# A change to a kernel

A Trainium2 kernel in Tile. Each change is traced through the code before it is run; then its result is given, and at the end why.

## The inputs

From the reference program:

~~~python
D_MODEL = 1024
BATCH = 1
SEQ = 256
DEPTH = 2
N_A_LAYERS = DEPTH // 2
N_B_LAYERS = DEPTH - N_A_LAYERS
MEM_TOKENS = 256
D_FF = 2816
HEAD_DIM = 64
MEM_HEADS = 4
MEM_WIDTH = MEM_HEADS * HEAD_DIM
MLSTM_HEADS = 4
MLSTM_HEAD_DIM = 192
MLSTM_WIDTH = MLSTM_HEADS * MLSTM_HEAD_DIM
MLSTM_CHUNK = 128
CONV_WIDTH = 4
DILATED_GROUPS = ((128, 1), (512, 4), (2048, 16))
HEADS_PER_GROUP = 4
N_DIL_HEADS = HEADS_PER_GROUP * len(DILATED_GROUPS)
DIL_WIDTH = N_DIL_HEADS * HEAD_DIM
A_IN_WIDTH = 4 * MLSTM_WIDTH + 2 * MLSTM_HEADS + MEM_WIDTH
B_IN_WIDTH = DIL_WIDTH + MEM_WIDTH
NUM_BUCKETS = 32
MAX_DISTANCE = 2048
RMS_EPS = 1e-6
NEG_INF = -1e30
ATTN_SCALE = HEAD_DIM ** -0.5
kernel_name = 'yoco_mlstm_dilated_macaron_hybrid'
_drawn_inputs = setup_inputs
def setup_inputs(seed: int = 0) -> dict:
    key = jax.random.key(seed)
    ks = iter(jax.random.split(key, 40))
    nrm = lambda shape, scale: jax.random.normal(next(ks), shape, jnp.float32) * scale
    gain = lambda shape: 1.0 + nrm(shape, 0.02)
    D, F = D_MODEL, D_FF
    return {
        'x': nrm((BATCH, SEQ, D), 1.0),
        'mem': nrm((BATCH, MEM_TOKENS, D), 1.0),
        'ffn1_norm': gain((DEPTH, D)),
        'ffn1_w_gate': nrm((DEPTH, D, F), D ** -0.5),
        'ffn1_w_up': nrm((DEPTH, D, F), D ** -0.5),
        'ffn1_w_down': nrm((DEPTH, F, D), F ** -0.5),
        'ffn2_norm': gain((DEPTH, D)),
        'ffn2_w_gate': nrm((DEPTH, D, F), D ** -0.5),
        'ffn2_w_up': nrm((DEPTH, D, F), D ** -0.5),
        'ffn2_w_down': nrm((DEPTH, F, D), F ** -0.5),
        'mix_norm': gain((DEPTH, D)),
        'mem_norm': gain((DEPTH, D)),
        'w_mem_kv': nrm((DEPTH, D, 2 * MEM_WIDTH), D ** -0.5),
        'mem_q_norm': gain((DEPTH, HEAD_DIM)),
        'mem_k_norm': gain((DEPTH, HEAD_DIM)),
        'a_w_in': nrm((N_A_LAYERS, D, A_IN_WIDTH), D ** -0.5),
        'a_conv': nrm((N_A_LAYERS, CONV_WIDTH, 2 * MLSTM_WIDTH), CONV_WIDTH ** -0.5),
        'a_gate_bias': jnp.concatenate([nrm((N_A_LAYERS, MLSTM_HEADS), 0.1),
                                        3.0 + nrm((N_A_LAYERS, MLSTM_HEADS), 0.5)], axis=-1),
        'a_h_norm': gain((N_A_LAYERS, MLSTM_HEADS, MLSTM_HEAD_DIM)),
        'a_w_out': nrm((N_A_LAYERS, MLSTM_WIDTH + MEM_WIDTH, D), (MLSTM_WIDTH + MEM_WIDTH) ** -0.5),
        'b_w_q': nrm((N_B_LAYERS, D, B_IN_WIDTH), D ** -0.5),
        'b_q_norm': gain((N_B_LAYERS, HEAD_DIM)),
        'b_w_out': nrm((N_B_LAYERS, DIL_WIDTH + MEM_WIDTH, D), (DIL_WIDTH + MEM_WIDTH) ** -0.5),
        'kv_norm': gain((D,)),
        'w_kv': nrm((D, 2 * DIL_WIDTH), D ** -0.5),
        'kv_k_norm': gain((HEAD_DIM,)),
        'rel_bias': nrm((NUM_BUCKETS, N_DIL_HEADS), 0.3),
    }
def setup_inputs(seed=0):
    import zlib
    import numpy as np
    out = dict(_drawn_inputs(seed))
    spreads = {}
    factors = {'ffn1_norm': 4.447,
     'ffn2_norm': 5.416,
     'mix_norm': 3.933,
     'mem_norm': 8.0,
     'mem_q_norm': 8.0,
     'mem_k_norm': 8.0,
     'a_h_norm': 6.461,
     'b_q_norm': 8.0,
     'kv_norm': 8.0,
     'kv_k_norm': 8.0,
     'rel_bias': 2.822}
    for name, (base, spread) in spreads.items():
        noise = np.random.default_rng([zlib.crc32(name.encode()), seed]).standard_normal(out[name].shape)
        drawn = base * np.exp(spread * noise) if base else spread * noise
        out[name] = __import__('jax').numpy.asarray(drawn.astype(out[name].dtype))
    for name, factor in factors.items():
        out[name] = (out[name] * factor).astype(out[name].dtype)
    return out
~~~

## The kernel

This version passes the check below. Parts that the changes do not touch are left out, as marked.

~~~python
from contextlib import ExitStack
import numpy as np
import concourse.bass as bass
import concourse.tile as tile
from concourse import mybir
F32 = mybir.dt.float32
F32R = mybir.dt.float32r
BF16 = mybir.dt.bfloat16
AF = mybir.ActivationFunctionType
ALU = mybir.AluOpType
AX = mybir.AxisListType
PSUM = bass.MemoryType.PSUM
DRAM = bass.MemoryType.DRAM
P = 128
D = 1024
NK = D // P
# ... lines 17 to 21 left out
DK = 192
MW = 768
# ... lines 24 to 33 left out
def turned(layer, which, b):
    return b < NB - 1 and ((layer, which) != (0, 1) or b > 1)
# ... lines 36 to 53 left out
PARTS = (("a", 0), ("b", 1), ("c", 3), ("d", 2))
# ... lines 55 to 57 left out
NEEDS = {1: "ab", 5: "c", 6: "", 2: "d", 7: "", 4: "", 3: ""}
FOLDED = {("kv",): 3, ("gu", 1, 1): 4, ("bq",): 5, ("mkv", 0): 7, ("mkv", 1): 8}
A_ORDER = (6, 7, 0, 1, 2, 3, 4, 5)
# ... lines 61 to 79 left out
def _stream():
    units = []
    def proj(key, name, index, cols, each):
        k = 0
        while k < NK:
            n = min(each, NK - k)
            width = n * sum(b - a for _, a, b in cols)
            units.append((key + (k,), (name, index, cols, k, n), width))
# ... lines 88 to 91 left out
    def single(key, name, index, lo, hi, kper):
        proj(key, None, index, ((name, lo, hi),), kper)
# ... lines 94 to 99 left out
    def ffn(layer, which):
        g, u, d = (f"ffn{which}_w_{s}" for s in ("gate", "up", "down"))
# ... lines 102 to 104 left out
        def dn(b):
            for c in range(2):
                rows = "turned" if turned(layer, which, b) else None
                units.append((("dn", layer, which, b, c), (d, layer, rows, 2 * b + c, 1), D))
        def st(b, m):
            for k in (0, 2):
                parts = tuple((layer, which, b, i, k) for n, i in PARTS if n in NEEDS[m])
                units.append((("st", layer, which, b, m, k), ("parts", layer, parts, k, 2), 1024))
        plan, left = _plan(layer, which)
        for step in plan:
            if step[0] == "memory":
                memory(MEMORY[layer, which, last])
            elif step[0] == "pre":
                c = next(order)
                units.append((("pre", c), ("b_w_out", 0, None, c, 1), D))
            else:
                last = step[1]
                {"gu": gu, "dn": dn, "st": st}[step[0]](*step[1:])
        gu(NB - 1)
        for b in left + [NB - 1]:
# ... lines 125 to 134 stand in the diff
        single(("kv", b), "w_kv", None, b * 512, (b + 1) * 512, 2)
    ffn(1, 1)
    for b in range(2):
        single(("bq", b), "b_q", None, b * 512, (b + 1) * 512, 2)
    rest = list(order)
    for c in B_ORDER:
        units.append((("bo", c), ("b_w_out", 0, None, c, 1) if c in rest else None, D))
    ffn(1, 2)
    return units
def _shared(units):
    parts = dict.fromkeys(p for _, src, _ in units if src and src[0] == "parts" for p in src[2])
    return [((layer, which, b, i, k),
             (None, layer, tuple((f"ffn{which}_w_{s}", (b + i % 2) * FB, (b + i % 2 + 1) * FB)
                                 for s in ("gate", "up")), k + i // 2 * 4, 2), 1024)
            for layer, which, b, i, k in parts]
def _pack(units, w):
    parts = []
    for _, src, _ in units + _shared(units):
        if src is None or src[0] == "parts":
            continue
        name, index, cols, k, n = src
        if cols is None or cols == "turned":
# ... lines 157 to 160 left out
            parts.append(a.reshape(-1))
            continue
        pieces = []
        for cname, lo, hi in cols:
            a = w[cname][index] if index is not None else w[cname]
            pieces.append(a[k * P:(k + n) * P, lo:hi].reshape(n, P, hi - lo))
        parts.append(np.concatenate(pieces, axis=2).transpose(1, 0, 2).reshape(-1))
    return np.concatenate(parts)
def _bucket(dist):
    max_exact = 16
    d_f = np.maximum(dist, 1).astype(np.float32)
    large = max_exact + (np.log(d_f / np.float32(max_exact)) / np.float32(np.log(2048 / max_exact))
                         * np.float32(16)).astype(np.int32)
    large = np.minimum(large, 31)
    return np.where(dist < max_exact, dist, large)
# ... lines 176 to 186 left out
    return np.concatenate([ident, tri, ones, hot, mask], axis=1)
# ... lines 188 to 192 left out
class _Model:
# ... lines 194 to 203 left out
        self.slots = {}
# ... lines 205 to 211 left out
        lo = ap.offset % a[0][0] if a[0][0] else ap.offset
# ... lines 213 to 219 left out
    def ready(self, ap, write=False, engine=None):
        name, lo, hi = self.span(ap)
        base, marks = self.marks.get(name, (0.0, ()))
# ... lines 223 to 225 left out
    def lag(self, before, engine, written=True):
# ... lines 227 to 229 left out
    def mark(self, ap, t, write, engine):
        name, lo, hi = self.span(ap)
        if name not in self.marks:
            return
        base, marks = self.marks[name]
        marks = [m for m in marks if not (lo <= m[0] and m[1] <= hi and m[2] <= t and write >= m[3])]
        self.marks[name] = (base, marks + [(lo, hi, t, write, engine)])
    def tile(self, key, bufs, t, bank=False):
        held = self.slots.setdefault(key, [])
        base = 0.0
        if len(held) >= bufs:
            old = held.pop(0)
            b, marks = self.marks.pop(old, (0.0, ()))
            base = max([b] + [m[2] + 0.2 for m in marks])
        held.append(t.tensor.name)
        if bank:
            self.banks.add(t.tensor.name)
        self.marks[t.tensor.name] = (base, [])
    def free(self, key, bufs):
        held = self.slots.get(key, [])
# ... lines 250 to 253 left out
    def product(self, columns, cycles, rows, outs, ins):
        window = 10.24 / 3
        at = max([self.ready(a, False, "tensor") for a in ins] +
# ... lines 257 to 264 left out
    def run(self, engine, cost, outs, ins, delay=0.0):
        at = max([self.ready(a, False, engine) for a in ins] +
# ... lines 267 to 325 left out
        self.model, self.pool, self.bufs = model, pool, bufs
        self.bank = space == PSUM
    def tile(self, shape, dtype, tag=None, bufs=None, name=None):
        kw = {k: v for k, v in (("tag", tag), ("bufs", bufs)) if v is not None}
        t = self.pool.tile(shape, dtype, name=name, **kw)
        self.model.tile((id(self), tag or name), bufs or self.bufs, t[:], self.bank)
        return t
# ... lines 333 to 336 left out
FREE = "free"
class _Chain:
    def __init__(self, steps, ready):
        self.steps, self.ready = steps, ready
        self.done, self.busy, self.free = False, False, False
class _Kernel:
# ... lines 343 to 349 left out
        self.offset = []
        off = 0
        for _, src, width in stored:
            self.offset.append(off)
            off += P * width if src and src[0] != "parts" else 0
        self.tiles = {}
# ... lines 356 to 360 left out
        self.raw = {}
        self.stored, self.slots, self.made, self.partp = {}, {}, {}, None
# ... lines 363 to 367 left out
        def pool(name, bufs=1, **kw):
# ... lines 369 to 376 left out
        self.work = pool("work", 2)
        self.mm = pool("mm", 2, space=PSUM)
        self.tp = pool("tp", 2, space=PSUM)
        self.acc = pool("acc", 4, space=PSUM)
        self.dram = pool("dram", space=DRAM)
        self.banks = {"tp": self.tp, "acc": self.acc}
        self.held = {"tp": 0, "acc": 0}
    def pool(self, ctx, name, bufs=1, **kw):
# ... lines 385 to 389 left out
    def spawn(self, steps):
        c = _Chain(steps, self.now)
        self.side.append(c)
        return c
# ... lines 394 to 423 left out
    def finish(self, *chains):
        for c in chains:
            while c is not None and not c.done:
                e = self.earliest() if not self.nested else c
                self.step(c if c.ready <= e.ready else e)
    def wait(self, *chains):
        for c in chains:
            while not c.done:
                self.model.latest = max(self.model.latest, c.ready + 0.01)
                yield
# ... lines 434 to 463 left out
        tiles = []
        for _ in range(n):
            tiles.append((yield from self.psum("acc", shape, name, True)))
# ... lines 467 to 470 left out
    def leaving(self, chain):
        def steps():
            yield from self.wait(chain)
            self.leave("tp")
        self.spawn(steps())
    def load_unit(self):
        i, self.loaded = self.loaded, self.loaded + 1
        src, width = self.units[i][1:]
        if src is None or src[0] == "parts":
            return
        raw = self.rawp.tile([P, 1024], F32, tag="raw", name=f"raw{i}")
# ... lines 482 to 485 left out
        self.raw[i] = raw
    def begin_parts(self, layer, which, plan, pool):
        self.partp, self.slots = pool, {}
# ... lines 489 to 493 left out
    def part_ready(self):
# ... lines 495 to 501 left out
        chains = [self.made.get(c) for c in self.before_part()]
        if not all(c is not None and c.done for c in chains):
            return False
        first = next(m for m in NEEDS if n in NEEDS[m])
        return self.index[("st",) + self.pairs[p] + (first, k)] <= self.next + SOON or \
            self.model.clock["sync"] < self.now + LEAD
    def next_part(self):
        p, n, i, k = self.todo.pop(0)
        pair = self.pairs[p]
        pool, tag = (self.work, "mem") if n == "a" and pair[:2] != (0, 1) else (self.partp, f"p{n}{k}")
        t = pool.tile([P, 1024], F32, tag=tag, name=f"p{n}{k}")
        self.slots[pair, n, k] = t
# ... lines 514 to 517 left out
    def remade(self, pair, m, k):
        a, b, c, d = (self.slots.get((pair, n, k)) for n in "abcd")
        if m in (2, 6):
            yield from self.wait(self.made[pair, 5, k])
# ... lines 522 to 526 left out
    def parts(self, i):
        n = self.units[i][2]
        return [slice(0, n // 2), slice(n // 2, n)] if i < 2 else [slice(0, n)]
    def emit_unit(self):
        i, self.next = self.next, self.next + 1
        key, src, width = self.units[i]
        hi = self.ring.tile([P, 1024], F32R, tag="hi", name=f"hi{i}")
        lo = self.ring.tile([P, 1024], F32R, tag="lo", name=f"lo{i}")
# ... lines 535 to 539 left out
        def steps(raw):
# ... lines 541 to 546 left out
            if src[0] == "parts" and SLOTS[key[4]][1]:
                yield from self.wait(self.made[key[1:4], SLOTS[key[4]][1], key[5]])
# ... lines 549 to 554 left out
            else:
                chunks = [(slice(j * each, (j + 1) * each), self.gains[gain][:, k + j:k + j + 1])
# ... lines 557 to 592 left out
        self.tiles[i] = (hi, lo, c)
# ... lines 594 to 614 left out
        key = self.units[i][0]
        raw = self.slots.get((key[1:4], SLOTS[key[4]][0], key[5])) if key[0] == "st" else self.raw.get(i)
# ... lines 617 to 625 left out
        at = max(model.ready(raw[:, :self.units[i][2]]),
                 model.free((id(self.ring), "hi"), RING), model.free((id(self.ring), "lo"), RING))
# ... lines 628 to 635 left out
        hi, lo, chain = self.tiles[i]
# ... lines 637 to 651 left out
    def transpose(self, out, in_, ident):
        self.pe.transpose(out, in_, ident)
        self.model.product(2 * P, 2 * P, P, [out], [in_])
    def mm3(self, ps, x, w, start, stop, more=False):
# ... lines 656 to 683 left out
    def transposed(self, src, hi, lo, chunks, gain=None):
        nc = self.nc
        ps = yield from self.psum("tp", [P, 4, P], "tps")
# ... lines 687 to 705 left out
        lo = self.keep.tile([P, NK, P], F32R, tag=f"xl{t}", name=f"xl{t}")
        return hi, lo
    def norm(self, t, h, gain, later):
        if h == 0:
            self.xT[t] = self.xt_tiles(t)
        else:
            yield from self.wait(self.normed[t][0])
# ... lines 713 to 722 left out
                self.rstd[t] = self.tiny.tile([P, 1], F32, tag=f"rstd{t}", bufs=2, name="rstd")
# ... lines 724 to 762 left out
    def freed_bank(self, *chains):
        for c in chains:
            while not c.free:
                e = self.earliest()
                self.step(c if c.ready <= e.ready else e)
# ... lines 768 to 780 left out
    def block(self, x, key, n, kper, after):
        b = self.bank
        self.bank = 1 - b
        ps = self.bank_of(b, str(key[0]))
        self.project(ps[:, :n], x, key, n, kper)
        self.holder[b] = self.spawn(after(ps))
        self.tick()
        return self.holder[b]
# ... lines 789 to 833 left out
    def ffn(self, layer, which, after, memory=None):
        with ExitStack() as ctx:
            self.ffn_in(layer, which, after, memory, self.pool(ctx, f"ffn{layer}{which}"))
    def ffn_in(self, layer, which, after, memory, fp):
        nc = self.nc
        acc, chains, hT, blocks, made = [], {}, {}, {}, {}
# ... lines 840 to 850 left out
        def activated(ps, t, out, last=False):
            yield from self.wait(self.stats[t])
            rstd = self.rstd[t]
            sil = self.work.tile([P, FB], F32, tag="ta", bufs=4, name="sil")
# ... lines 855 to 860 left out
        def hidden(b, t):
            def steps(ps):
                h = self.work.tile([P, FB], F32, tag="ta", bufs=4, name="h")
                yield from activated(ps, t, h, (b, t) == (NB - 1, 1))
                tp = yield from self.psum("tp", [P, 512], "tph")
                for c in range(2):
                    self.transpose(tp[:, c * P:(c + 1) * P], h[:, c * P:(c + 1) * P], self.ident)
                yield
                yield from room(b, t)
                hh, hl = (fp.tile([P, 512], F32R, tag=tag, bufs=4, name=tag)[:, :FB] for tag in ("hh", "hl"))
                yield from self.split(hh, hl, tp[:, :FB])
                self.leave("tp")
                hT[b, t] = [tuple(a[:, c * P:(c + 1) * P] for a in (hh, hl)) for c in range(2)]
            return steps
        def hidden_blocks(b, t):
            def steps(ps):
                h = self.work.tile([P, FB], F32, tag="ta", bufs=4, name="h")
                yield from activated(ps, t, h)
                if b not in blocks:
                    yield from self.vacant(fp, "hb", HB)
                    yield from held_by(turning, HB)
                if b not in blocks:
                    blocks[b] = fp.tile([P, 4, 2, 2, 32], F32, tag="hb", bufs=HB, name="hb")
                nc.vector.transpose(blocks[b][:, :, :, t, :].rearrange("p j c t -> p c j t"),
                                    h.rearrange("p (c j e) -> p c j e", c=2, j=4))
            return steps
        def placed(b, before):
            yield from self.wait(*before)
# ... lines 889 to 911 left out
        def steps(b):
            return hidden_blocks if turned(layer, which, b) else hidden
        def gu(b, t):
            follow(b, t, self.block(t, ("gu", layer, which, b), 512, 2, steps(b)(b, t)))
        def add(t, f, a):
            nc.vector.scalar_tensor_tensor(self.x[t][:, f], a, 0.5, self.x[t][:, f],
                                           ALU.mult, ALU.add)
        def dn(b, t):
            if len(acc) == t:
                self.freed_bank(*[made[t, i] for i in range(2)])
                acc.append([self.acc.tile([P, 512], F32, tag="acc", name=f"acc{t}{h}")
                            for h in range(2)])
            self.finish(chains.pop((b, t)))
            parts = hT.pop((b, t))
# ... lines 926 to 928 left out
            groups = [(slice(h * 512, (h + 1) * 512), acc[t][h], b == 0, last) for h in range(2)]
# ... lines 930 to 951 left out
        def sums():
            yield from self.wait(*self.normed[0], *self.normed[1])
# ... lines 954 to 967 left out
            part = [xs[i // 2][:, i % 2 * 4:i % 2 * 4 + 4, :] for i in range(4)]
# ... lines 969 to 982 left out
        def seventh(b, m):
            self.finish(chains["sums"])
            s, bank = seven.setdefault(b, {}), None
            first = m in (1, 5, 6)
            if m == 6:
                self.held["tp"] += 1
                s[m] = None, self.tp.tile([P, 512], F32, tag="tp", name="gups")
# ... lines 990 to 1010 left out
            def total(before, out, a, c, tag=None):
                def steps():
                    yield from self.wait(*[s[n] for n in before])
                    if tag:
                        s[out] = self.work.tile([P, 512], F32, tag=tag, name=out)
                    nc.vector.tensor_tensor(s[out], a, s[c], ALU.add)
# ... lines 1017 to 1022 left out
            def halved(before, a, *which):
                def steps():
                    if before:
                        yield from self.wait(s[before])
                        yield FREE
                    yield from hidden_blocks(*which)(s[a] if before else ps)
# ... lines 1029 to 1064 left out
                ps = [self.acc.tile([P, 512], F32, tag="acc", name="gups") for _ in range(2)]
# ... lines 1066 to 1069 left out
                ps = [self.acc.tile([P, 512], F32, tag="acc", name="gups") for _ in range(2)]
# ... lines 1071 to 1091 left out
    def memory_kv(self, layer, pool):
# ... lines 1093 to 1096 left out
        chains = []
        def keys(m):
            def steps(ps):
                kn = self.work.tile([P, 512], F32, tag="kn", name="kn")
                yield from self.wait(self.mem_stats[m])
                rstd = self.mem_rstd[m]
                nc.scalar.activation(vm[:, m, :], ps[:, 256:], AF.Copy, scale=rstd)
                yield from self.head_norm(ps[:, :256], 4, kn[:, :256], rstd)
                tp = yield from self.psum("tp", [P, 4, P], "tpk")
                for c in range(2):
                    self.transpose(tp[:, c, :], kn[:, c * P:(c + 1) * P], self.ident)
                yield
                nc.scalar.activation(kmT[:, :, m * P:(m + 1) * P], tp[:, :2, :], AF.Copy, scale=mk)
                self.leave("tp")
            return steps
        ps = []
# ... lines 1113 to 1133 left out
    def memory_attn(self, qT, rq, scaled, layer, dst):
        nc = self.nc
        kmT, vm, chains = self.mem
        yield from self.wait(*chains)
        yield from self.when(kmT, vm, *qT)
        turned = []
# ... lines 1140 to 1145 left out
        yield from self.wait(*scaled)
        for j, ps in enumerate(scores):
# ... lines 1148 to 1155 left out
            for c in range(2):
                nc.scalar.activation(p[:, c, :], ps[:, c, :], AF.Exp, bias=nm[:, c:c + 1],
                                     scale=rq[:, j, c:c + 1], accum_out=den[:, c:c + 1])
# ... lines 1159 to 1183 left out
    def out_part(self, key, t, acc, haT, order, chunks, after=None, halves=False):
        nc = self.nc
        last = chunks[-1] == order[-1]
        pairs = [(c, h) for c in chunks for h in range(2)]
        if halves:
            pairs.sort(key=lambda i: i[1])
        if last:
            pairs = pairs[:-2 * TAIL] + [(c, h) for h in range(2) for c in chunks[-TAIL:]]
        for c, h in pairs:
            wh, wl = self.get(key, c)
            self.until(max(self.model.ready(a) for a in (wl, haT[c][1])))
            f = slice(h * 512, (h + 1) * 512)
            self.mm3(acc[h], haT[c], (wh[:, f], wl[:, f]),
                     c == order[0], c == order[-1])
            if c == order[-1]:
                nc.vector.tensor_tensor(self.x[t][:, f], acc[h], self.x[t][:, f], ALU.add)
            if h == 1:
                self.release(key, c)
            self.tick()
        if last:
            for h in range(2):
                after(t, h)
    def mixer_a(self, after):
        nc, io = self.nc, self.io
        with ExitStack() as ctx:
            mp = self.pool(ctx, "ma")
            convw = self.tiny.tile([P, 12, 4], F32, name="convw")
# ... lines 1211 to 1218 left out
            vx = mp.tile([P, 13 * P], F32, name="vx")
            vx = vx[:, :8 * (DK + 1)].rearrange("p (t h e) -> p t h e", t=2, h=4)
            nc.gpsimd.memset(vx[:, :, :, DK:DK + 1], 1.0)
            qT = [mp.tile([P, 3, 256], F32, name=f"qT{i}") for i in range(2)]
            kT = [mp.tile([P, 3, 256], F32, name=f"kT{i}") for i in range(2)]
# ... lines 1224 to 1236 left out
            ha = [mp.tile([P, MW], F32, name=f"ha{t}") for t in range(2)]
            def query(t):
                def steps(ps):
                    yield from self.wait(self.stats[t])
                    rstd = self.rstd[t]
                    nc.vector.scalar_tensor_tensor(g[:, t, :], ps[:, 256:264], rstd, gbias,
                                                   ALU.mult, ALU.add)
                    qn = self.work.tile([P, 512], F32, tag="kn", name="qn")
                    yield from self.query_rms(ps[:, :256], 4, qn[:, :256], rq[t], rstd, scaled[t])
                    tp = yield from self.psum("tp", [P, 4, P], "tpq")
                    for c in range(2):
                        self.transpose(tp[:, c, :], qn[:, c * P:(c + 1) * P], self.ident)
                    yield
                    nc.scalar.activation(qmT[t], tp[:, :2, :], AF.Copy, scale=mq)
                    self.leave("tp")
                return steps
            def gates():
                f = g[:, :, 4:8]
                nc.vector.scalar_tensor_tensor(ab, f, -1.0, f, ALU.mult, ALU.max)
                nc.vector.tensor_scalar(nlf, f, -1.0, 0.0, ALU.mult, ALU.max)
                yield
                nc.scalar.activation(ab, ab, AF.Exp, scale=-1.0)
                nc.scalar.activation(ab, ab, AF.Ln, bias=1.0)
                yield
                nc.vector.tensor_tensor(nlf, nlf, ab, ALU.add)
                yield
                pu = yield from self.psum("acc", [P, 512], "pu")
# ... lines 1264 to 1269 left out
                self.leave("acc")
                nc.vector.tensor_tensor_scan(ncg, uT, uT, 0.0, ALU.max, ALU.max)
                nc.vector.tensor_scalar(ncg, ncg, -1.0, None, ALU.mult)
# ... lines 1273 to 1281 left out
                nc.vector.tensor_copy(uc, tpu[:, :16].rearrange("p (t c) -> p t c", t=2))
                self.leave("tp")
                nc.vector.tensor_tensor(em, uc[:, :, 0:4], g[:, :, 0:4], ALU.subtract)
                nc.vector.tensor_tensor(em, em, uc[:, :, 4:8], ALU.add)
                yield
                nc.scalar.activation(em, em, AF.Exp)
                yield from self.when(hgain)
                nc.vector.tensor_scalar(hgain, hgain, 0.5, None, ALU.mult)
# ... lines 1290 to 1341 stand in the diff
                for h in (2 * pair, 2 * pair + 1):
                    e = mp.tile([P, 384], F32, tag="hh", bufs=4, name="e")
                    nc.vector.tensor_scalar(e[:, 0:256], ncb[:, h, :], uc[:, 0, h:h + 1], 0.0,
                                            ALU.add, ALU.min)
                    nc.vector.tensor_scalar(e[:, 256:384], ncb[:, h, P:256], uc[:, 1, h:h + 1], 0.0,
                                            ALU.add, ALU.min)
                    es.append(e)
                yield
                for e in es:
                    nc.scalar.activation(e, e, AF.Exp)
                    for s in (slice(0, P), slice(256, 384)):
                        nc.gpsimd.affine_select(e[:, s], e[:, s], pattern=[[1, P]],
                                                compare_op=ALU.is_ge, fill=0.0, base=0,
                                                channel_multiplier=-1)
                yield
                yield from self.wait(*wait)
                yield from self.when(kT[pair], qT[pair], *es)
                banks = yield from self.psums(2, [P, 512], "sc")
                for n in range(2):
                    for cols, s, t in ((slice(0, 256), slice(0, P), slice(0, 256)),
                                       (slice(256, 384), slice(P, 256), slice(P, 256))):
                        for j, ps in enumerate(banks):
                            c, r = (2 * j, slice(0, P)) if n == 0 else \
                                   (1, slice(64 * j, 64 * j + 64))
                            self.matmul(ps[:, cols], kT[pair][r, c, s], qT[pair][r, c, t],
                                        n == 0 and t.start == 0, n == 1, True)
                yield
                for ps, e in zip(banks, es):
                    w = mp.tile([P, 384], F32, tag="hl", bufs=4, name="w")
# ... lines 1371 to 1378 stand in the diff
                pn3 = pn[:, :2 * (DK + 1)].rearrange("p (t e) -> p t e", t=2)
                self.matmul(pn3[:, 0, :], w[:, 0:P], vx[:, 0, h, :], True, True)
                self.matmul(pn3[:, 1, :], w[:, P:256], vx[:, 0, h, :], True, False)
                self.matmul(pn3[:, 1, :], w[:, 256:384], vx[:, 1, h, :], False, True)
                yield
                den = self.small.tile([P, 2], F32, tag="dn", name="dn")
                nd = self.small.tile([P, 2], F32, tag="dn2", name="nd")
                nc.vector.tensor_copy(den, pn3[:, :, DK])
                nc.vector.scalar_tensor_tensor(nd, den, -1.0, den, ALU.mult, ALU.max)
                nc.vector.tensor_tensor(nd, nd, em[:, :, h], ALU.max)
                nc.vector.reciprocal(nd, nd)
                hm = mp.tile([P, 2, DK], F32, tag="hh", bufs=4, name="hm")
# ... lines 1391 to 1397 stand in the diff
                    nc.scalar.activation(junk[:, :DK], hm[:, t, :], AF.Square,
                                         accum_out=ss[:, t:t + 1])
                r = self.rpow(ss, 2, 1.0 / DK)
                yield
                f = slice(h * DK, (h + 1) * DK)
# ... lines 1403 to 1424 stand in the diff
                    yield from self.when(*[ha[t][:, c * P:(c + 1) * P] for c in chunks])
                    yield from self.transposed(ha[t], *haTt[t], chunks)
                    yield
            query_chains, memory_chains, half = [], [], []
            def remember(t):
                yield from self.wait(*memory_chains[:t])
                yield from self.memory_attn([qmT[t][:, c, :] for c in range(2)],
                                            rq[t].rearrange("p (c j) -> p j c", j=2), scaled[t], 0,
                                            lambda: haM[t])
            def first_block(t):
# ... lines 1435 to 1469 stand in the diff
    def shared_in(self, kp):
        nc, io = self.nc, self.io
        kT = kp.tile([P, 6, 256], F32, name="kTs")
        v = kp.tile([P, 2, MW], F32, name="vs")
        rel = self.tiny.tile([32, 12], F32, name="rel")
        kg = self.kg
        def biases():
            nc.sync.dma_start(rel, io["rel_bias"])
            hot = self.work.tile([32, 384], F32, tag="ta", bufs=4, name="hot")
            nc.sync.dma_start(hot, io["consts"][0:32, 384:768])
            mask = self.work.tile([12, 384], F32, tag="ta", bufs=4, name="mask")
# ... lines 1481 to 1484 left out
            rr = self.work.tile([12, 384], F32, tag="ta", bufs=4, name="rr")
            nc.vector.tensor_tensor(rr, pb[0:12, :384], mask, ALU.add)
# ... lines 1487 to 1489 left out
        def taken(b, t):
            nk = (8, 4, 0)[b]
            def steps(ps):
                yield from self.wait(self.stats[t])
                rstd = self.rstd[t]
                if nk < 8:
                    v0 = (0, 0, 256)[b]
                    nc.scalar.activation(v[:, t, v0:v0 + 512 - nk * 64], ps[:, nk * 64:],
                                         AF.Copy, scale=rstd)
                if nk:
                    kn = self.work.tile([P, 512], F32, tag="kn", name="kn")
                    yield from self.head_norm(ps[:, :nk * 64], nk, kn[:, :nk * 64], rstd)
                    tp = yield from self.psum("tp", [P, 4, P], "tpk")
                    for c in range(nk // 2):
                        self.transpose(tp[:, c, :], kn[:, c * P:(c + 1) * P], self.ident)
                    nc.scalar.activation(kT[:, 4 * b:4 * b + nk // 2, t * P:(t + 1) * P],
                                         tp[:, :nk // 2, :], AF.Copy, scale=kg)
                    self.leave("tp")
            return steps
        def kept(name, a, chains):
            yield from self.wait(*chains)
            self.kept[name] = self.dram.tile([P, a.free_size()], F32, name=f"kept{name}")
            nc.sync.dma_start(self.kept[name], a)
        self.spawn(biases())
        self.kept, chains = {}, []
# ... lines 1515 to 1521 left out
    def mixer_b(self, after):
        nc, io = self.nc, self.io
        with ExitStack() as ctx:
            mp = self.pool(ctx, "mb")
            self.kT = mp.tile([P, 6, 256], F32, name="kTs")
# ... lines 1527 to 1534 left out
            qT = [mp.tile([P, NK, P], F32, name=f"qTb{t}") for t in range(2)]
            rq = [self.tiny.tile([P, 16], F32, name=f"rqb{t}") for t in range(2)]
            haT, scaled = [None, None], [[], []]
            def query(b, t):
                def steps(ps):
                    qn = self.work.tile([P, 512], F32, tag="kn", name="qn")
                    yield from self.wait(self.stats[t])
                    rstd = self.rstd[t]
                    yield from self.query_rms(ps, 8, qn, rq[t][:, 8 * b:8 * b + 8], rstd, scaled[t])
                    tp = yield from self.psum("tp", [P, 4, P], "tpq")
                    for c in range(4):
                        self.transpose(tp[:, c, :], qn[:, c * P:(c + 1) * P], self.ident)
                    nc.scalar.activation(qT[t][:, 4 * b:4 * b + 3, :], tp[:, 0:3, :], AF.Copy, scale=qg)
                    nc.scalar.activation(qT[t][:, 4 * b + 3, :], tp[:, 3, :], AF.Copy, scale=mq)
                    self.leave("tp")
                return steps
            def score(t, p, queries, before, out):
                yield from self.wait(*queries, *before)
# ... lines 1553 to 1558 left out
                    tiles = [self.work.tile([P, 3, P], F32, tag="ta", bufs=4, name="s")
                             for _ in lanes]
# ... lines 1561 to 1572 left out
                yield from self.wait(scaled[t][p])
# ... lines 1574 to 1584 left out
            def attend(t, j, scored, tiles, pT):
                yield from self.wait(scored)
# ... lines 1587 to 1607 left out
            def values(t, p, lanes, pT, before):
                yield from self.wait(*lanes, *before)
# ... lines 1610 to 1624 left out
            def remember(t, queries, before):
                yield from self.wait(*queries, *before)
# ... lines 1627 to 1630 left out
            def attention(t):
                queries = []
                for p in range(2):
                    queries.append(self.block(t, ("bq", p), 512, 2, query(p, t)))
                    pT, tiles = [[], []], []
                    before = lanes[0][2 * p:2 * p + 2] + pairs[0][p:p + 1] if t else []
                    before += lanes[t][:2] if t and p else []
                    scored = self.spawn(score(t, p, queries[p:], before, tiles))
# ... lines 1639 to 1643 left out
            def out(t, pool, tag):
                chunks = [tuple(a[:, c, :] for a in haT[t]) for c in range(NK)]
                acc = [pool.tile([P, 512], F32, tag=tag, name=f"oacc{t}{h}") for h in range(2)]
# ... lines 1647 to 1657 left out
    def run(self, stop=None):
        nc, io = self.nc, self.io
        self.x, self.xT = [], [None, None]
        self.rstd, self.stats, self.normed = [None, None], [None, None], [[], []]
# ... lines 1662 to 1667 left out
        ps = self.tp.tile([P, 512], F32, tag="tp", name="warm")
# ... lines 1669 to 1672 left out
        heads = [g[:, 72 + i:73 + i] for i in range(6)]
# ... lines 1674 to 1677 left out
        def load_x(t):
            self.x.append(self.keep.tile([P, D], F32, name=f"x{t}"))
            nc.sync.dma_start(self.x[t], io["x"][0, t * P:(t + 1) * P, :])
            self.rstd[t] = self.tiny.tile([P, 1], F32, tag=f"rstd{t}", bufs=2, name="rstd")
# ... lines 1682 to 1694 left out
        def store(t, h):
            f = h if isinstance(h, slice) else slice(h * 512, (h + 1) * 512)
# ... lines 1697 to 1716 left out
                return
            self.mixer_b(store if stop == 5 else then(6))
        if stop == 5:
            return
        self.ffn(1, 2, store)
_PLAIN = ["x", "mem", "a_gate_bias", "a_h_norm", "rel_bias"]
def _arrays(inputs):
    w = {k: np.asarray(v) for k, v in inputs.items()}
# ... lines 1725 to 1730 stand in the diff
    arrays["conv"] = np.ascontiguousarray(w["a_conv"][0].T.reshape(12, P, 4).transpose(1, 0, 2))
    heads = [w["mem_k_norm"][0], w["mem_k_norm"][1], w["mem_q_norm"][0], w["mem_q_norm"][1],
             w["kv_k_norm"], w["b_q_norm"][0]]
    norms = [w["ffn1_norm"][0], w["mix_norm"][0], w["ffn2_norm"][0], w["kv_norm"],
             w["ffn1_norm"][1], w["mix_norm"][1], w["ffn2_norm"][1], w["mem_norm"][0],
             w["mem_norm"][1]]
    arrays["gains"] = np.concatenate([a.reshape(NK, P).T for a in norms] +
                                     [np.concatenate([a, a])[:, None] for a in heads], axis=1)
    arrays["consts"] = _consts()
    arrays["xT"] = np.ascontiguousarray(w["x"][0].T.reshape(4, 2, P, 2 * P).transpose(0, 2, 1, 3))
    w["memT"] = np.ascontiguousarray(w["mem"][0].T.reshape(2, 4, P, 2 * P).transpose(0, 2, 1, 3)).reshape(2 * P, D)
# ... lines 1742 to 1747 left out
def kernel(**inputs):
# ... lines 1749 to 1753 left out
    io = {k: nc.dram_tensor(f"in_{k}", a.shape, mybir.dt.from_np(a.dtype), kind="ExternalInput").ap()
          for k, a in arrays.items()}
    out = nc.dram_tensor("out_0", (1, 256, D), F32, kind="ExternalOutput").ap()
# ... lines 1757 to 1760 left out
~~~

## The check

Each version is built for the chip and then run in the instruction-level simulator with its race detector on. The run must end, and the outputs must be finite and agree with the reference within bounds. A version can fail by a data race, a semaphore race, a deadlock, NaN or inf, wrong values, a read of memory that it has not written, or a refusal by the build. The simulator fills memory that was never written with NaN and refuses most reads of bytes that still belong to an earlier tile. Tile gives a tile its slot at its first write; tiles of one tag take their slots in the order in which the code first writes them, while other ready work may be reordered; a deadlock over slots is found when the kernel is built.

## Change 1, to the kernel above

~~~diff
--- before.py
+++ after.py
@@ -125,10 +125,8 @@
             dn(b)
     ffn(0, 1)
     single(("a", "gq"), "a_gq", None, 0, 264, 3)
-    for key, lo in (("q0", 0), ("k0", MW), ("v0", 2 * MW),
-                    ("q1", 384), ("k1", MW + 384), ("v1", 2 * MW + 384),
-                    ("o0", 3 * MW), ("o1", 3 * MW + 384)):
-        single(("a", key), "a_w_in", 0, lo, lo + 384, 2)
+    for b in range(6):
+        single(("a", b), "a_in", None, b * 512, (b + 1) * 512, 2)
     rows(("ao",), "a_w_out", 0, A_ORDER)
     ffn(0, 2)
     for b in range(3):
@@ -1290,52 +1288,54 @@
                 for t in range(2):
                     half.append(self.small.tile([P, 1], F32, tag=f"half{t}", bufs=1, name="half"))
                     nc.vector.tensor_scalar(half[t], self.rstd[t], 0.5, None, ALU.mult)
-            def conv(pre, base, dst):
+            def conv(pre, chunks):
                 yield from self.when(*pre)
-                y = mp.tile([P, 3, 256], F32, tag="y", bufs=2, name="y")
-                for c in range(3):
+                for at, i, dst in chunks:
                     tp = yield from self.psum("tp", [P, 512], "tpc")
                     for t in range(2):
-                        self.transpose(tp[:, t * P:(t + 1) * P], pre[t][:, c * P:(c + 1) * P],
+                        self.transpose(tp[:, t * P:(t + 1) * P], pre[t][:, at * P:(at + 1) * P],
                                        self.ident)
-                    w = convw[:, base + c, :]
+                    w = convw[:, i, :]
                     yield
-                    nc.scalar.activation(y[:, c, :], tp[:, :256], AF.Copy, scale=w[:, 3:4])
+                    y = mp.tile([P, 256], F32, tag="y", bufs=6, name="y")
+                    nc.scalar.activation(y, tp[:, :256], AF.Copy, scale=w[:, 3:4])
                     yield
                     for j in range(1, 4):
-                        nc.vector.scalar_tensor_tensor(y[:, c, j:], tp[:, :256 - j], w[:, 3 - j:4 - j],
-                                                       y[:, c, j:], ALU.mult, ALU.add)
+                        nc.vector.scalar_tensor_tensor(y[:, j:], tp[:, :256 - j], w[:, 3 - j:4 - j], y[:, j:],
+                                                       ALU.mult, ALU.add)
                     self.leave("tp")
                     yield
-                    nc.scalar.activation(dst[:, c, :], y[:, c, :], AF.Tanh, scale=0.5)
+                    nc.scalar.activation(dst, y, AF.Tanh, scale=0.5)
                     yield
-                    nc.vector.scalar_tensor_tensor(dst[:, c, :], dst[:, c, :], 1.0, y[:, c, :],
-                                                   ALU.add, ALU.mult)
-            def qk(name, base, dst, between=lambda t: None):
+                    nc.vector.scalar_tensor_tensor(dst, dst, 1.0, y, ALU.add, ALU.mult)
+            def part(i):
+                kind, i = divmod(i, 6)
+                return (qT, kT)[kind][i // 3][:, i % 3, :]
+            def qk(b, groups, between=lambda t: None):
                 pre = []
                 def copy(t):
                     def steps(ps):
-                        pr = self.work.tile([P, 384], F32, tag="ta", bufs=4, name="pre")
-                        nc.scalar.activation(pr, ps[:, :384], AF.Copy, scale=self.rstd[t])
+                        pr = mp.tile([P, 512], F32, tag="pre", bufs=4, name="pre")
+                        nc.scalar.activation(pr, ps, AF.Copy, scale=self.rstd[t])
                         pre.append(pr)
                         yield
                     return steps
                 for t in range(2):
                     between(t)
-                    c = self.block(t, ("a", name), 384, 2, copy(t))
+                    c = self.block(t, ("a", b), 512, 2, copy(t))
                 self.finish(c)
-                return self.spawn(conv(pre, base, dst))
-            def vproj(pair):
-                def copy(t):
-                    def steps(ps):
-                        nc.scalar.activation(vx[:, t, 2 * pair:2 * pair + 2, 0:DK],
-                                             ps[:, :384].rearrange("p (h e) -> p h e", h=2),
-                                             AF.Copy, scale=self.rstd[t])
-                        yield
-                    return steps
-                for t in range(2):
-                    c = self.block(t, ("a", f"v{pair}"), 384, 2, copy(t))
-                self.finish(c)
+                at, chains = 0, []
+                for g in groups:
+                    chains.append(self.spawn(conv(pre, [(at + n, i, part(i)) for n, i in enumerate(g)])))
+                    at += len(g)
+                return chains
+            def value(t):
+                def steps(ps):
+                    nc.scalar.activation(vx[:, t, 0:2, 0:DK], ps[:, :384].rearrange("p (h e) -> p h e", h=2),
+                                         AF.Copy, scale=self.rstd[t])
+                    nc.scalar.activation(vx[:, t, 2, 0:P], ps[:, 384:], AF.Copy, scale=self.rstd[t])
+                    yield
+                return steps
             def scores(pair, wait, ws):
                 yield from self.when(uc, ncb)
                 es = []
@@ -1371,8 +1371,11 @@
                     nc.vector.scalar_tensor_tensor(w, ps[:, :384], DK ** -0.5 / 4, e, ALU.mult, ALU.mult)
                     self.leave("acc")
                     ws.append(w)
-            def head(h, scored, ws):
+            def head(h, scored, ws, before):
                 yield from self.wait(scored)
+                while len(before) < 2:
+                    yield 0.05
+                yield from self.wait(*before)
                 w = ws[h % 2]
                 yield from self.when(w)
                 pn = yield from self.psum("acc", [P, 512], "pn")
@@ -1391,7 +1394,7 @@
                 nc.vector.tensor_tensor(hm, pn3[:, :, :DK],
                                         nd.unsqueeze(2).to_broadcast([P, 2, DK]), ALU.mult)
                 self.leave("acc")
-                yield
+                yield FREE
                 ss = self.small.tile([P, 2], F32, tag="ss", name="ssh")
                 for t in range(2):
                     junk = self.work.tile([P, 512], BF16, tag="junk", bufs=1, name="junk")
@@ -1403,22 +1406,33 @@
                 for t in range(2):
                     nc.vector.scalar_tensor_tensor(ha[t][:, f], hm[:, t, :], r[:, t:t + 1],
                                                    hgain[:, f], ALU.mult, ALU.mult)
-            def heads(pair, wait):
+            def heads(pair, wait, before):
                 ws = []
                 scored = self.spawn(scores(pair, wait, ws))
-                return [self.spawn(head(2 * pair + j, scored, ws)) for j in range(2)]
-            def oproj(pair, wait, ts):
-                def gated(t):
-                    def steps(ps):
-                        sg = self.work.tile([P, 384], F32, tag="ta", bufs=4, name="sg")
-                        nc.scalar.activation(sg, ps[:, :384], AF.Tanh, scale=half[t])
-                        yield from self.wait(*wait)
-                        f = slice(pair * 384, (pair + 1) * 384)
-                        nc.vector.scalar_tensor_tensor(ha[t][:, f], sg, 1.0, ha[t][:, f],
-                                                       ALU.add, ALU.mult)
-                        yield
-                    return steps
-                return [self.block(t, ("a", f"o{pair}"), 384, 2, gated(t)) for t in ts]
+                return [self.spawn(head(2 * pair + j, scored, ws, before)) for j in range(2)]
+            def gate(t, ps, parts):
+                n = ps.free_size()
+                sg = mp.tile([P, 512], F32, tag="pre", bufs=4, name="sg")[:, :n]
+                nc.scalar.activation(sg, ps, AF.Tanh, scale=half[t])
+                yield FREE
+                lo = 0
+                for f, wait in parts:
+                    yield from self.wait(*wait)
+                    width = f.stop - f.start
+                    nc.vector.scalar_tensor_tensor(ha[t][:, f], sg[:, lo:lo + width], 1.0, ha[t][:, f],
+                                                   ALU.add, ALU.mult)
+                    lo += width
+                    yield
+            def value_gate(t):
+                def steps(ps):
+                    nc.scalar.activation(vx[:, t, 2, P:DK], ps[:, :64], AF.Copy, scale=self.rstd[t])
+                    nc.scalar.activation(vx[:, t, 3, 0:DK], ps[:, 64:256], AF.Copy, scale=self.rstd[t])
+                    yield from gate(t, ps[:, 256:], [(slice(0, 256), chains)])
+                return steps
+            def last_gate(t):
+                def steps(ps):
+                    yield from gate(t, ps, [(slice(256, 384), chains), (slice(384, MW), chains1)])
+                return steps
             def turned(t, parts):
                 for chunks, waits in parts:
                     yield from self.wait(*waits)
@@ -1435,35 +1449,42 @@
                 query_chains.append(self.block(t, ("a", "gq"), 264, 3, query(t)))
                 if t == 1:
                     query_chains.append(self.spawn(gates()))
-            waits = [qk("q0", 0, qT[0], first_block), qk("k0", 6, kT[0])]
-            vproj(0)
-            self.finish(*query_chains)
-            chains = heads(0, waits)
+            waits = qk(0, [(0, 1, 2, 6)], first_block)
+            early, late = qk(1, [(7, 8), (3, 4)])
+            values = []
+            for t in range(2):
+                values.append(self.block(t, ("a", 2), 512, 2, value(t)))
+                if t == 1:
+                    self.finish(*query_chains)
+                    chains = heads(0, [*waits, early], values)
             for t in range(2):
                 memory_chains.append(self.spawn(remember(t)))
-            waits = [qk("q1", 3, qT[1]), qk("k1", 9, kT[1])]
-            vproj(1)
-            self.finish(*chains)
-            chains1 = heads(1, waits)
+            waits = [late, *qk(3, [(5, 9, 10, 11)])]
+            gated0 = []
+            for t in range(2):
+                gated0.append(self.block(t, ("a", 4), 512, 2, value_gate(t)))
+                if t == 0:
+                    self.finish(*chains)
+                    chains1 = heads(1, waits, gated0)
             haT, haTt = [None, None], [None, None]
-            gated0 = oproj(0, chains, [0, 1])
             first, rest = [], []
             for t in range(2):
-                gated1 = oproj(1, chains1, [t])[0]
+                gated1 = self.block(t, ("a", 5), 512, 2, last_gate(t))
                 tiles = self.xt_tiles(t)
                 haT[t] = [tuple(a[:, c, :] for a in tiles) for c in range(6)] + \
                          [tuple(a[:, c, :] for a in haM[t]) for c in range(2)]
                 haTt[t] = tiles
-                first.append(self.spawn(turned(t, [([0, 1, 2], [gated0[t]])])))
-                rest.append(self.spawn(turned(t, [([3, 4, 5], [first[t], gated1])])))
+                first.append(self.spawn(turned(t, [([0, 1], [gated0[t]])])))
+                rest.append(self.spawn(turned(t, [([2, 3, 4, 5], [first[t], gated1])])))
+            self.freed_bank(*chains1)
             acc = [[self.acc.tile([P, 512], F32, tag="acc", name=f"oacc{t}{h}") for h in range(2)]
                    for t in range(2)]
             for t in range(2):
                 self.finish(memory_chains[t], first[t])
-                self.out_part("ao", t, acc[t], haT[t], A_ORDER, A_ORDER[:5])
+                self.out_part("ao", t, acc[t], haT[t], A_ORDER, A_ORDER[:4])
             for t in range(2):
                 self.finish(rest[t])
-                self.out_part("ao", t, acc[t], haT[t], A_ORDER, A_ORDER[5:], after)
+                self.out_part("ao", t, acc[t], haT[t], A_ORDER, A_ORDER[4:], after)
     def shared_kv(self):
         with ExitStack() as ctx:
             self.shared_in(self.pool(ctx, "kv"))
@@ -1725,6 +1746,9 @@
     units = _stream()
     a = w["a_w_in"][0]
     w["a_gq"] = np.concatenate([a[:, 4 * MW + 8:], a[:, 4 * MW:4 * MW + 8]], axis=1)
+    q, k, v, o = (a[:, i * MW:(i + 1) * MW] for i in range(4))
+    w["a_in"] = np.concatenate([q[:, :384], k[:, :384], q[:, 384:640], v[:, :512], q[:, 640:], k[:, 384:],
+                                v[:, 512:], o], axis=1)
     w["b_q"] = w["b_w_q"][0].reshape(D, 4, 2, P).transpose(0, 2, 1, 3).reshape(D, D)
     arrays = {k: np.ascontiguousarray(w[k]) for k in _PLAIN}
     arrays["a_h_norm"] = arrays["a_h_norm"].reshape(1, MW)
~~~

### Trace

1. Hunks in order.
- H1 `_stream`: eight 384-wide units become six 512-wide units `("a", b)` of `a_in`, 2 k-chunks each.
- H2 `conv`: takes a chunk list; `y` becomes [P,256], tag "y", bufs=6; `part(i)` is new; `pre` becomes [P,512] in `mp`, tag "pre", bufs=4; `vproj` becomes `value`.
- H3 `head`: waits on `before`.
- H4: `yield FREE` after `leave("acc")`.
- H5: `gate`, `value_gate`, `last_gate` replace `oproj`; `sg` takes tag "pre"; `vx`, `ha`.
- H6: new block order, `heads` spawned inside loops, `turned` chunks, `freed_bank(*chains1)`, split of `A_ORDER`.
- H7 `_arrays`: `a_in` is built.

2. Unit width. `width = n * sum(b - a ...)` = 2·512 = 1024, equal to the [P,1024] `raw`, `hi` and `lo` tiles. With `index` None, `_pack` reads `w[cname]` = `w["a_in"]`, set in H7. Keys are requested as gq, 0, 1, 2, 3, 4, 5, the stream's order. `ps[:, :512]` is one bank.

3. Columns of `a_in`: 384+384+256+512+128+384+256+768 = 3072 = 6·512.
- Block 0: q0..383, k0..127; chunks q0,q1,q2,k0 = (0,1,2,6).
- Block 1: k128..383, q384..639 = (7,8),(3,4).
- Block 2: v0..511.
- Block 3: q640..767, k384..767 = (5,9,10,11).
- Block 4: v512..767, o0..255.
- Block 5: o256..767.
Each group matches. `part(6)` = `kT[0][:,0]`, `part(5)` = `qT[1][:,2]`, `part(11)` = `kT[1][:,2]`. `convw[:, i]` keeps q at 0..5, k at 6..11, as the old `base + c`. In `qk(1, ...)` `at` is 0, then 2.

4. `vx` coverage. `value` writes heads 0,1 and head 2 columns 0..127 (v384..511). `value_gate` writes head 2 columns 128..191 from `ps[:, :64]` and head 3 from `ps[:, 64:256]` (192 wide, v576..767). Column DK comes from the memset. All are ScalarE PSUM reads into SBUF, which is legal.

5. Can a head trace its `vx` read before the write? Heads 0,1 wait on `values`, complete when `heads(0, ...)` is called. Heads 2,3 get `gated0` with one entry, spin in `while len(before) < 2: yield 0.05`, then wait for both chains. The spin could hang only if the main line finishes a head first; `self.finish(*chains)` names pair 0 only, and block (t=1, 4) follows directly. Whether `step` accepts 0.05 is decided in lines left out. Cycle test: `gated0` waits on `chains` (pair 0), finished at t == 0; `last_gate` waits on `chains1`, which waits on `gated0`. No loop closes.

6. Score waits. Pair 0 needs q0..2,k0..2: `[*waits, early]` covers (0,1,2,6) and (7,8). Pair 1 needs 3,4,5,9,10,11: `[late, *qk(3, ...)]` covers them.

7. Gate columns. `value_gate`: `ha[0:256]` with o0..255, needing heads 0,1. `last_gate`: `sg[0:128]` onto `ha[256:384]` (head 1), `sg[128:512]` onto `ha[384:768]` after `chains1`. `turned` chunks 0,1 are columns 0..255 after `gated0[t]`; chunks 2..5 come after `gated1`. `A_ORDER[:4]` = (6,7,0,1), the rest (2,3,4,5): start flag on chunk 6, stop on chunk 5. TAIL is not printed; four chunks leave more room than the old three.

8. Did a wait on `half` go? The old `oproj` came after `finish(*query_chains)`, as does `value_gate`; `gates()` is in `query_chains` and fills `half`. `self.rstd[t]` in block 0 is read as before. Nothing was lost here.

9. Tag "pre", 4 slots, write order: P00,P01 (block 0), P10,P11 (block 1), P30,P31 (block 3), S40,S41, S50,S51. Each tile's writer follows its `tile()` with no yield. The fifth tile P30 needs a slot, held by P00 until the transposes of conv 0. Is conv 0 fully traced before P30? `finish(*query_chains)` does not force it, but chains step by modelled time and blocks 1, 2 and half of 3 lie between; the model's `tile` delays `base` only for accesses already marked. Tile's release depends on all accessors, so a late-traced read does not read foreign data; the exposure is a build deadlock if ScalarE waits for a slot ahead of work the release needs. The old code had that shape with tag "ta" shared more widely; the new tag has fewer users.

10. S40 (7th tile) needs a slot from block 1's tiles, read by `early` and `late`. `late` was spawned three blocks before. S50 (9th) needs one among P30,P31,S40,S41. S40 is released by its DVE multiply, which waits on finished `chains`; P30 by conv 3, which needs only tp banks and `y`. S51 likewise. S50 and S51 stay live until `chains1` ends, and no later tile of the tag exists. Neither pair-1 heads nor scores use "pre", so holding them blocks nothing.

11. Tag "y", 6 slots. Live convs: each holds one `y` at a time, released by its last `scalar_tensor_tensor`. At most four conv chains exist, below 6. `y` is fully written by the Copy before the shifted adds.

12. PSUM. `mm` banks: `gate` yields FREE after the Tanh, the last read of `ps`, so block (1,5) can reuse the bank while `last_gate(0)` waits. `tp` has 2 banks; `early`, `late` and conv 0 each take one through `self.psum` and `leave` before the next; none holds one while waiting for another. `acc`: the four direct `oacc` tiles need all banks. `freed_bank(*chains1)` steps until both heads pass `leave("acc")`, so `sc` and `pn` of pair 1 are traced before. Memory attention banks: `remember` was spawned before block 3, three blocks earlier; its bank handling is partly left out. `gated1` is not sure to be done at this point, but `rest` waits on it.

13. Tags "hh" and "hl", 4 slots. Scores for pair 1 start after `finish(*chains)`, as before: e,e,hm,hm of pair 0 are traced and releasable; pair 1 takes e,e then hm,hm. Its two `w` tiles wait for `gated0`, two of four slots.

14. Space. `y`: old 2·3072 = 6144 B, new 6·1024 = 6144 B. Tag "pre" adds 4·2048 = 8192 B per partition to pool "ma". Known `mp` tiles: vx 6656, qT/kT 12288, ha 6144, y 6144, hh/hl 12288, pre 8192 = 51712 B, plus left-out tiles. The FFN pool, open at other times, has hh/hl 16384, hb tiles and 4096 B part slots and is probably of similar size or larger, and the pools are scoped separately. The ring and raw counts are left out, so the total cannot be formed. `vx` is declared as 13·P columns rather than 1544, which leaves its placement unexplained by the printed lines.

15. Weighing. Indices, coverage and waits all close on printed lines. The open risks, in order: SBUF space with 8 KiB more (refusal), then a slot deadlock on "pre" or `acc`. Neither is shown certain. The riskiest new access is heads 2,3 reading `vx` columns written by block 4, closed by `yield from self.wait(*before)` after the length loop. The version should pass.

Verdict before the run: it passes the check (chance of passing: 66 in 100).

### Result

The version passed the check. It also gave the right result on a Trainium2 chip.

## Why change 1 passed

A near version deadlocked:

~~~text
DeadlockException: Deadlock detected!
Tile y_2312 (needed by I-2334, InstActivation from kernel.py::288) is waiting for a slot of tag 'y' (without tag= or offset=, a tile's tag is its name) of pool 'ma' (bufs=2); all of that tag's slots are held by y_2193, y_2311.
Tile raw109_2396 (needed by I-2397, InstDMACopy from kernel.py::288) is waiting for a slot of tag 'raw' of pool 'raw' (bufs=6); all of that tag's slots are held by raw103_2236, raw104_2272, raw105_2279, raw106_2336, raw107_2342, raw108_2351.
Tile tpc_2402 (needed by I-2403, InstMatmult from kernel.py::651) is waiting for a slot of tag 'tp' of pool 'tp' (bufs=2); all of that tag's slots are held by tpc_2321, tpc_2381.
[cut]
~~~

From that version to this one (the hunks that bear on the fault; one other is left out):

~~~diff
--- before.py
+++ after.py
@@ -1291,6 +1291,5 @@
             def conv(pre, chunks):
                 yield from self.when(*pre)
-                y = mp.tile([P, 4, 256], F32, tag="y", bufs=2, name="y")
-                for c, (at, i, dst) in enumerate(chunks):
+                for at, i, dst in chunks:
                     tp = yield from self.psum("tp", [P, 512], "tpc")
                     for t in range(2):
@@ -1299,14 +1298,15 @@
                     w = convw[:, i, :]
                     yield
-                    nc.scalar.activation(y[:, c, :], tp[:, :256], AF.Copy, scale=w[:, 3:4])
+                    y = mp.tile([P, 256], F32, tag="y", bufs=6, name="y")
+                    nc.scalar.activation(y, tp[:, :256], AF.Copy, scale=w[:, 3:4])
                     yield
                     for j in range(1, 4):
-                        nc.vector.scalar_tensor_tensor(y[:, c, j:], tp[:, :256 - j], w[:, 3 - j:4 - j],
-                                                       y[:, c, j:], ALU.mult, ALU.add)
+                        nc.vector.scalar_tensor_tensor(y[:, j:], tp[:, :256 - j], w[:, 3 - j:4 - j], y[:, j:],
+                                                       ALU.mult, ALU.add)
                     self.leave("tp")
                     yield
-                    nc.scalar.activation(dst, y[:, c, :], AF.Tanh, scale=0.5)
+                    nc.scalar.activation(dst, y, AF.Tanh, scale=0.5)
                     yield
-                    nc.vector.scalar_tensor_tensor(dst, dst, 1.0, y[:, c, :], ALU.add, ALU.mult)
+                    nc.vector.scalar_tensor_tensor(dst, dst, 1.0, y, ALU.add, ALU.mult)
             def part(i):
                 kind, i = divmod(i, 6)
~~~

The weakest place was the slot life of `y` in `conv`. `qk(0, ...)` spawns one conv and `qk(1, [(7, 8), (3, 4)])` two more, so three chains can be open together. The near version gave each chain one `y` of [P, 4, 256] with `bufs=2`, kept until its last chunk.

Its message shows a third tile, y_2312, waiting while y_2193 and y_2311 hold both slots. The blocked InstActivation is the Copy out of `tp`, so that chain keeps its bank. tpc_2402 then waits for tag 'tp', held by tpc_2321 and tpc_2381. Likely a chain that owns a `y` slot needs that bank for its next chunk, which closes the cycle; the message is cut and does not name the pair. The `raw` wait is likely a consequence.

The first half of the rule is stated in the check, and the message fits both halves: a tile takes its slot at first write and keeps it to its last access. The line that keeps it right is `y = mp.tile([P, 256], F32, tag="y", bufs=6, name="y")` inside the chunk loop. A `y` now lives for one chunk, needs no further bank before release, and four chains in all share six slots. The earlier kernel also had `bufs=2`; there each `qk` call spawned one chain after two more blocks, which likely kept them apart. Either half of the `y` change alone: not run.

The trace in hindsight. Step 11 decided it: one `y` per chain, four chains, six slots. It did not link `y` to `tp`, and step 15 left that risk unranked.

Step 12's "none holds one while waiting for another" is true of "tp" banks but is no check across tags: `y` is first written between `self.psum("tp", ...)` and `self.leave("tp")`, so a conv holds a bank while taking a `y` slot. Step 12 does name the wrong holder for `mm`: `self.bank = 1 - b` in `block` alternates the two banks, so block (1,5) reuses the bank of `value_gate(1)`, not that of `last_gate(0)`.

Step 14's sum, 51712 B, recounts; its "probably of similar size or larger" was a guess. Steps 5, 7 and 12 rested on left-out lines; step 9 rested on modelled time.

The pass settles space, the 0.05 yield, TAIL, and slots of "pre" and `acc` for this schedule.

To carry over. When a change splits work into more concurrent chains that share a tag, count the open chains against `bufs`, and check whether a chain keeps that tile while it waits for a PSUM bank that another chain holds until it gets a slot of the same tag.
